# A change to a kernel

A Trainium2 kernel in raw Bass. Each change is traced through the code before it is run; then its result is given, and at the end why.

## The inputs

From the reference program:

~~~python
D_MODEL = 1024
BATCH = 1
SEQ = 512
DEPTH = 1
HEAD_DIM = 64
FOX_HEADS = 6
FOX_WIDTH = FOX_HEADS * HEAD_DIM
POOL_GROUPS = 4
POOL_GROUP_DIM = 64
POOL_WINDOWS = (2, 4, 8, 16)
POOL_WIDTH = POOL_GROUPS * POOL_GROUP_DIM
NSA_HEADS = 6
NSA_KV_HEADS = 2
NSA_REP = NSA_HEADS // NSA_KV_HEADS
NSA_WIDTH = NSA_HEADS * HEAD_DIM
KV_WIDTH = NSA_KV_HEADS * HEAD_DIM
N_BRANCH = 3
CMP_LEN = 32
CMP_STRIDE = 16
CMP_HIDDEN = 256
SEL_BLOCK = 64
SEL_TOPN = 16
WINDOW = 512
FORCE_SCORE = 1.0e4
Q_BLOCK = 128
MIX_WIDTH = FOX_WIDTH + POOL_WIDTH + NSA_WIDTH
IN_SPLITS = (FOX_WIDTH, FOX_WIDTH, FOX_WIDTH, FOX_HEADS, POOL_WIDTH, NSA_WIDTH,
             KV_WIDTH, KV_WIDTH, KV_WIDTH, KV_WIDTH, KV_WIDTH, KV_WIDTH, NSA_HEADS * N_BRANCH)
IN_WIDTH = 3 * FOX_WIDTH + FOX_HEADS + POOL_WIDTH + NSA_WIDTH + 6 * KV_WIDTH + NSA_HEADS * N_BRANCH
MEM_LEN = 256
MEM_HEADS = 4
MEM_HEAD_DIM = D_MODEL // MEM_HEADS
N_GROUPS = 4
EXPERTS_PER_GROUP = 4
FINE_TOP_K = 2
EXPERT_FF = 512
~~~

The reference program's inputs, by name, type and shape:

~~~text
x: float32 [1, 512, 1024]
mem: float32 [1, 256, 1024]
mix_norm_g: float32 [1, 1024]
w_in: float32 [1, 1024, 2584]
fox_forget_b: float32 [1, 6]
pool_w: float32 [1, 4, 64, 64]
pool_scale: float32 [1, 256]
cmp_pe_k: float32 [1, 32, 64]
cmp_pe_v: float32 [1, 32, 64]
cmp_w1_k: float32 [1, 2048, 256]
cmp_w2_k: float32 [1, 256, 64]
cmp_w1_v: float32 [1, 2048, 256]
cmp_w2_v: float32 [1, 256, 64]
nsa_gate_b: float32 [1, 18]
w_out: float32 [1, 1024, 1024]
xattn_norm_g: float32 [1, 1024]
mem_norm_g: float32 [1, 1024]
xattn_wq: float32 [1, 1024, 1024]
xattn_wk: float32 [1, 1024, 1024]
xattn_wv: float32 [1, 1024, 1024]
xattn_wo: float32 [1, 1024, 1024]
ffn_norm_g: float32 [1, 1024]
router_coarse_w: float32 [1, 1024, 4]
router_coarse_b: float32 [1, 4]
router_fine_w: float32 [1, 1024, 16]
router_fine_b: float32 [1, 16]
exp_w_gate: float32 [1, 16, 1024, 512]
exp_w_up: float32 [1, 16, 1024, 512]
exp_w_down: float32 [1, 16, 512, 1024]
final_norm_g: float32 [1024]
~~~

## The kernel

This version passes the check below. Parts that the changes do not touch are left out, as marked.

~~~python
import concourse.bass as bass
from concourse import mybir
from contextlib import ExitStack
F32 = mybir.dt.float32
F32R = mybir.dt.float32r
BF16 = mybir.dt.bfloat16
I32 = mybir.dt.int32
ALU = mybir.AluOpType
ACT = mybir.ActivationFunctionType
AX = mybir.AxisListType
P = 128
D = 1024
KD = D // P
T = 512
NT = T // P
# ... lines 16 to 33 left out
NEXP = 16
# ... lines 35 to 41 left out
RAW = 3
# ... lines 43 to 47 left out
CHUNK = 96
N_CONST, N_CONST2, N_ROWS = 6, 12, 17
SMALL = 64
NOVER = 14
MAXCH = NEXP + NOVER
NLIST = MAXCH + 1
# ... lines 54 to 63 left out
def build(nc, A, C, out):
    O = offsets()
    with ExitStack() as ctx:
# ... lines 67 to 89 left out
        tok = sb("tok", [P, 4, D])
        work = sb("work", [P, 2624])
# ... lines 92 to 108 left out
        ltok = sb("ltok", [P, NLIST], I32)
        lwt = sb("lwt", [P, NLIST])
        xidx = sb("xidx", [P, 1], I32)
# ... lines 112 to 115 left out
        etab = sb("etab", [P, MAXCH + 1], I32)
        tabs = sb("tabs", [P, MAXCH + 4 + NEXP + NT + NLIST + 2 + CHUNK])
        ps = [ctx.enter_context(nc.psum_tensor(f"ps{i}", [P, 512], F32)) for i in range(8)]
        h3d = dram("h3d", [T + P, D])
# ... lines 120 to 155 left out
        X, at = carve(0, NT, D)
# ... lines 157 to 165 left out
        first_hot = work[:, 2096:2096 + NT * CHUNK].rearrange("p (t s) -> p t s", t=NT)
# ... lines 167 to 172 left out
        Pr = [work[:, 512 * b:512 * b + 512] for b in range(3)] + [tok[:, b, 0:512] for b in range(2)]
        PTr = [work[:, 1536 + 512 * b:2048 + 512 * b] for b in range(2)] \
# ... lines 175 to 178 left out
        tri = work[:, 0:T]
        vwT = tok[:, 3, 0:T]
        cw_raw = tok[:, 1, :]
        gtok = work[0:2 * N_CMP, 0:2 * CMP_HID].rearrange("p (k n) -> p k n", k=2)
        wsm = work[:, 1800:1800 + KD * SMALL_W].rearrange("p (k c) -> p k c", k=KD)
        wrt = work[:, 2000:2000 + KD * ROUT_W].rearrange("p (k c) -> p k c", k=KD)
        zT = work[0:2 * SMALL_W, 1280:1280 + T]
        rT = work[0:2 * ROUT_W, 2080:2080 + T]
        UW = T + 16
        bf_stage = work[:, 640:640 + 5 * P]
        cumr = work[0:FOX_H, 1600:1600 + 2 * T].rearrange("p (b t) -> p b t", b=2)
        Ub, Sa, Sb = (work[:, UW * b:UW * (b + 1)] for b in range(3))
        pooled = work[:, 3 * UW:3 * UW + 2 * T].rearrange("p (f t) -> p f t", f=2)
        identb, maskb, maskc, sut, ones = (bfc[:, P * b:P * (b + 1)] for b in range(5))
        invw, corr, pscale = pcon[:, :, 0:1], pcon[:, :, 1:17], pscale_t[:, :].unsqueeze(2)
# ... lines 194 to 204 left out
        gsum = work[0:NB, 512:1024].rearrange("p (k n) -> p k n", k=2)
# ... lines 206 to 212 left out
        xghi, xglo = (w[:, :, 0:CHUNK] for w in xg_wide)
        hehi, helo = (w[:, :, 0:CHUNK] for w in he_wide)
        picked = tok[0:CHUNK, 2, :]
        first_rows = tok[:, 3, 0:8 * CHUNK].rearrange("p (k t) -> p k t", k=8)
        sg, he = work[0:CHUNK, 0:FF], work[0:CHUNK, FF:2 * FF]
# ... lines 218 to 225 stand in the diff
            at += w
        hgrid, tiew, eiota, tokid, cgrid, dummy, siota = cut
        def cols(w, c0, n):
            return w[:, c0:c0 + n].rearrange("(k p) n -> p k n", p=P)
        win, wout = A["w_in"][0], A["w_out"][0]
# ... lines 231 to 412 left out
        pool_chain = sem("pool_chain")
# ... lines 414 to 465 left out
        r_exp = sem("r_exp")
# ... lines 467 to 473 left out
        first_done = sem("first_done")
        list_mm = sem("list_mm")
        list_done = sem("list_done")
        zero_done = sem("zero_done")
        zero_out = sem("zero_out")
        h3_out = [sem(f"h3_out{t}") for t in range(NT)]
# ... lines 480 to 484 left out
        xg_in = sem("xg_in")
# ... lines 486 to 504 left out
        TURNS_KNOWN, PADS_ZERO = 9, 23
# ... lines 506 to 510 left out
        def _(sp):
            def load_piece(n):
                if n >= RAW:
                    sp.wait_ge(lo_done, n - RAW + 1)
                for c0, src in pieces[n]:
                    w = src.shape[2]
                    dst = raw[:, n % RAW, :].rearrange("p (k n) -> p k n", k=src.shape[1])[:, :, c0:c0 + w]
                    sp.dma_start(dst, src).then_inc(raw_full[n % RAW], 16)
            x_t = A["x"][0].rearrange("(t p) d -> t p d", p=P)
            m_t = A["mem"][0].rearrange("(t p) d -> t p d", p=P)
            sp.dma_start(X[:, 0, :], x_t[0]).then_inc(x_full[0], 16)
            sp.dma_start(gbc[:, :], A["mix_norm_g"].to_broadcast([P, D])).then_inc(gain_full, 16)
            load_piece(0)
            for t in range(1, NT):
                sp.dma_start(X[:, t, :], x_t[t]).then_inc(x_full[t], 16)
# ... lines 526 to 552 left out
            for t in range(NT):
                sp.dma_start(X[:, t, :], x_t[t]).then_inc(x_full[t], 16)
# ... lines 555 to 576 left out
            for t in range(NT):
                sp.wait_ge(evac["dve"], evacs(of_piece[ND - 1][t], "dve"))
                sp.dma_start(xod[t * P:(t + 1) * P, :], X[:, t, :]).then_inc(xo_out, 16)
                if t < NT - 1:
                    sp.wait_ge(h_done, N3 + t + 1)
                    sp.dma_start(h3d[t * P:(t + 1) * P, :], H3[:, t, :]).then_inc(h3_out[t], 16)
# ... lines 583 to 589 left out
            sp.dma_start(h3d[(NT - 1) * P:NT * P, :], H3[:, NT - 1, :]).then_inc(h3_out[NT - 1], 16)
            for t in range(NT):
                sp.wait_ge(h3_out[t], 16)
            sp.wait_ge(pick_mm, 2)
            sp.wait_ge(pool_chain, TURNS_KNOWN)
            def expert_of(c):
                return sp.value_load(etab[0:1, bass.ds(c, 1)], min_val=0, max_val=NEXP - 1)
# ... lines 597 to 610 left out
            loops = sp.value_load(etab[0:1, MAXCH:MAXCH + 1], min_val=NSMALL - 2, max_val=(MAXCH - 1) // 2 - 2)
# ... lines 612 to 628 left out
            for t in range(NT):
                sp.dma_start(X[:, t, :], xo_t[t]).then_inc(x_full[t], 16)
# ... lines 631 to 636 left out
        def _(pool):
            pool.memset(half[:, :], -0.5).then_inc(pool_chain, 1)
            pool.memset(spare[:, 0:1], 0.0).then_inc(pool_chain, 1)
            pool.memset(zeroi[:, :], 0).then_inc(pool_chain, 1)
            pool.wait_ge(pool_chain, 3)
# ... lines 642 to 683 left out
            for b in range(2):
                h0, n = 4 * b, (4, 2)[b]
                for part, rows_ in enumerate((q_hi, q_lo)):
                    for r in range(2):
                        at = 64 + 2 * part + r
                        pool.dma_start(qb[b][at:at + 1, 0:n, :], rows_[NSA_H * r + h0:NSA_H * r + h0 + n, :])                            .then_inc(rows_in, 16)
# ... lines 690 to 694 left out
            pool.wait_ge(zero_out, 32)
            table = [P, NEXP, NEXP]
            pool.wait_ge(r_step, 6)
            pool.tensor_tensor(here, here, eiota.unsqueeze(1).to_broadcast(table), ALU.mult).then_inc(pool_chain, 1)
            pool.wait_ge(pool_chain, 4)
            width = NEXP
            n = 4
            while width > 1:
                width //= 2
                dst = here[:, :, 0:width] if width > 1 else who[:, 0:NEXP].unsqueeze(2)
                pool.tensor_tensor(dst, here[:, :, 0:width], here[:, :, width:2 * width], ALU.add).then_inc(pool_chain, 1)
                n += 1
                pool.wait_ge(pool_chain, n)
# ... lines 708 to 735 stand in the diff
                pool.tensor_tensor(yw[0:CHUNK, b:b + 1], lwt[0:CHUNK, bass.ds(c, 1)], spare[0:CHUNK, 0:1], ALU.add)\
# ... lines 737 to 753 stand in the diff
            for m in (mhi, mlo):
                pad = m[:, 0:(KD + KF) * P].rearrange("p (k t) -> p k t", t=P)[:, :, CHUNK:P]
                pool.memset(pad.bitcast(F32), 0.0).then_inc(pool_chain, 1)
            assert n + 3 == PADS_ZERO
            pool.wait_ge(xg_in, 16)
            pool.wait_ge(xg_tp, 4)
            gather(ltok[0:SMALL, 2:3], SMALL)
            loops = pool.value_load(etab[0:1, MAXCH:MAXCH + 1], min_val=NSMALL - 2, max_val=(MAXCH - 1) // 2 - 2)
            def add_rows(j, n, rows_):
                copy_tokens(yidx, rows_, j - 1)
# ... lines 764 to 766 left out
                add(rows_)
            def step(j, parity, ahead, behind):
                pool.wait_ge(xg_in, 16 * j + 16)
                pool.wait_ge(xg_tp, 2 * j + 4)
                copy_tokens(xidx, ahead, j + 2)
                pool.wait_ge(steps, 4 * j)
                pause()
                gather(xidx[0:ahead, :], ahead)
# ... lines 775 to 785 left out
            for r in range(2):
                pool.tensor_tensor(tok_last[0:CHUNK, r:r + 1], ltok[0:CHUNK, bass.ds(last + r, 1)], zeroi[0:CHUNK, :], ALU.add)\
# ... lines 788 to 795 left out
        def _(act):
# ... lines 797 to 808 left out
            def split_expert(m, h=None):
                full, need = moe_full(m)
                act.wait_ge(full, need if h is None else 16 * h + need)
                if m in (4, 6):
                    wait_consumed(act, ND + m % MSPLIT - SPLIT)
                elif m == 5:
                    act.wait_ge(route_mm, 2)
                elif h is None:
                    act.wait_ge(used, m - MSPLIT + 1)
                else:
                    act.wait_ge(used, 6 * h + (m - MRAW))
                a.activation(moe_split(m)[0], moe_raw(m), ACT.Copy).then_inc(hi_done, 5 if m == 4 else 1)
            def square(q, src, dst=None):
                if NT <= q < N3:
                    act.wait_ge(ntp_done, 2 * (q - 1))
                a.activation(tok[:, 2 + q % 2, :] if dst is None else dst, src, ACT.Square, accum_out=stat[:, 0, q:q + 1]).then_inc(ss_done, 1)
            def norm_hi(q, dst, t):
                for b in range(2):
                    act.wait_ge(ntp_done, 2 * q + b + 1)
                    src = ps[4 + 2 * (q % 2) + b][:, :].rearrange("p (k t) -> p k t", k=4)
                    a.activation(dst[:, 4 * b:4 * b + 4, t * P:(t + 1) * P], src, ACT.Copy).then_inc(ntp_hi, 1)
# ... lines 830 to 835 left out
            def heads_out(dst, h0, bank, scale, last_inc=True):
                a.activation(dst[0:64, h0, :], bank[0:64, :], ACT.Copy, scale=scale)
                return a.activation(dst[0:64, h0 + 1, :], bank[64:128, :], ACT.Copy, scale=scale)
            def halves_in(key, idx, bank):
                for e in range(2):
                    rows_ = slice(64 * e, 64 * e + 64)
                    if (key, idx) in (("nq1", 1), ("win", 0)):
                        K_ = KA["s" if key == "nq1" else "w"]
                        a.activation(K_[0:64, e, :], bank[rows_, :], ACT.Copy)
                        ins = a.activation(K_[64:128, e, :], bank[rows_, :], ACT.Copy)
                    else:
                        h = (4 if key == "nq1" else 2 * idx) + e
                        ins = a.activation(QA[rows_, h, :], bank[rows_, :], ACT.Copy, scale=DH ** -0.5)
# ... lines 849 to 1096 left out
            act.dma_start(h3d[T:T + P, :], tok[:, 0, :]).then_inc(zero_out, 16)
            act.dma_start(xod[T:T + P, :], tok[:, 0, :]).then_inc(zero_out, 16)
# ... lines 1099 to 1114 left out
            R = work[:, 0:2048]
            act.wait_ge(r_step, 4)
            a.activation(R[:, 96:112], R[:, 80:96], ACT.Exp).then_inc(r_exp, 1)
            act.wait_ge(r_step, 5)
            a.activation(R[:, 392:396], R[:, 388:392], ACT.Exp).then_inc(r_exp, 1)
# ... lines 1120 to 1202 left out
            def last_hi(r):
                act.wait_ge(used_s, 4 * end + (6 + 2 * r))
                for b in range(2):
                    rows_ = slice(SMALL * b, SMALL * (b + 1))
                    a.activation(y_last[r][rows_, 512 * b:512 * b + 512], ps[4][rows_, :], ACT.Copy).then_inc(y_hi_done, 1)
# ... lines 1208 to 1214 left out
        def _(dve):
# ... lines 1216 to 1221 left out
            def link(ins):
                dve.wait_ge(dch, mark(ins))
# ... lines 1224 to 1241 left out
            def split_expert(m, h=None):
                dve.wait_ge(hi_done, NMP + m - 3 if h is None else 6 * h + (NMP + m - 7))
                hi, lo = moe_split(m)
                v.tensor_tensor(lo, moe_raw(m), hi.bitcast(F32), ALU.subtract).then_inc(lo_done, 5 if m == 4 else 1)
            def by_lane(ap):
                return ap.rearrange("t (q k) -> t q k", k=KD)
            def norm(q, src, dst=None):
                dve.wait_ge(rms_done, q + 1)
                dst = tok[:, 2 + q % 2, :] if dst is None else dst
                gain = gbc[:, :]
                if N3 <= q < N4:
                    dst, src, gain = dst.rearrange("t (k q) -> t q k", k=KD), by_lane(src), by_lane(gain)
                v.scalar_tensor_tensor(dst, src, stat[:, 2, q:q + 1], gain, ALU.mult, ALU.mult).then_inc(h_done, 1)
            def norm_lo(q, dst, hi, t):
                for b in range(2):
# ... lines 1257 to 1259 left out
                    v.tensor_tensor(dst[sl], src, hi[sl].bitcast(F32), ALU.subtract).then_inc(ntp_lo, 1)
# ... lines 1261 to 1263 left out
            def pool_tile(f, bank):
# ... lines 1265 to 1267 left out
                src, dst = Ub, Sa
                width = 1
                spans = {}
                while width < POOL_WINDOWS[2 * f + 1]:
# ... lines 1272 to 1278 left out
                    src, dst = dst, (Sb if dst is Sa else Sa)
# ... lines 1280 to 1313 left out
            def halves_lo(key, idx, bank):
                if (key, idx) == ("nq1", 1):
                    dve.wait_ge(cw_used, NPART)
                for e in range(2):
                    rows_, other = slice(64 * e, 64 * e + 64), slice(64 - 64 * e, 128 - 64 * e)
# ... lines 1319 to 1361 left out
            dve.wait_ge(pool_chain, 3)
# ... lines 1363 to 1390 left out
            v.tensor_tensor(wrt, wrt, gf[:, :].unsqueeze(2).to_broadcast([P, KD, ROUT_W]), ALU.mult).then_inc(scaled_done, 1)
# ... lines 1392 to 1394 left out
            def gate_logits():
# ... lines 1396 to 1407 left out
                v.reciprocal(zz[:, 5, :, FOX_H:], zz[:, 5, :, FOX_H:]).then_inc(gate_done, 1)
# ... lines 1409 to 1412 left out
            for n in range(3, KEY["out0"]):
# ... lines 1414 to 1446 left out
                if ORDER[n] == "fv1":
# ... lines 1448 to 1466 left out
                    v.tensor_tensor(pall, pall, cst[:, 4, :].unsqueeze(2).to_broadcast([P, 2 * HB, CMP_PAD]), ALU.mult)\
# ... lines 1468 to 1470 left out
            def maxes(j):
                for u, i, kind, heads, nb in PA.three_of(j):
                    n, c = len(heads), PA.col(u)
                    dve.wait_ge(PA.scores_done, u + 1)
                    v.tensor_reduce(nmax[:, c:c + n], ps[u % 3][:, 0:P * nb * n].rearrange("p (e k) -> p e k", e=n), AX.X, ALU.max,
                                    negate=True).then_inc(PA.max_done, 1)
            def scales(j):
                for u, i, kind, heads, nb in PA.three_of(j):
                    n, c = len(heads), PA.col(u)
                    dve.wait_ge(PA.exp_done, u + 1)
                    link(v.reciprocal(rden[:, c:c + n], den[:, c:c + n]))
# ... lines 1482 to 1500 left out
            def cross_attention():
                for k in range(PX.STEPS + 1):
                    if PX.has(k):
                        dve.wait_ge(PX.scores_done, k + 1)
                        c = PX.col0 + k
                        v.tensor_reduce(nmax[:, c:c + 1], ps[k % 3][:, 0:MEM], AX.X, ALU.max, negate=True)\
                            .then_inc(PX.max_done, 1)
                    u = k - 1
                    if PX.has(u):
                        c = PX.col0 + u
                        dve.wait_ge(PX.exp_done, u + 1)
                        link(v.reciprocal(rden[:, c:c + 1], den[:, c:c + 1]))
# ... lines 1513 to 1549 left out
            for t in range(NT):
                norm(N2 + t, X[:, t, :])
# ... lines 1552 to 1563 left out
            def norm_last(t):
                norm(N3 + t, X[:, t, :], H3[:, t, :])
# ... lines 1566 to 1574 left out
            R = work[:, 0:2048]
            square_of = [P, NEXP, NEXP]
            before = tok[:, 1, 256:512].rearrange("p (e f) -> p e f", e=NEXP)
            v.tensor_tensor(before, eiota.unsqueeze(1).to_broadcast(square_of), eiota.unsqueeze(2).to_broadcast(square_of),
                            ALU.is_lt).then_inc(r_step, 1)
            turn_of, ends, key, big = R[:, 680:696], R[:, 696:712], R[:, 712:728], R[:, 728:744]
            cap, base, over, exc = R[:, 744:760], R[:, 760:776], R[:, 776:792], R[:, 792:808]
            def r3(at, c, t=NT):
                return R[:, at:at + t * c].rearrange("p (t c) -> p t c", t=t)
            L = r3(0, ROUT_W)
# ... lines 1585 to 1590 stand in the diff
            link(v.tensor_tensor(L, ps[2][:, 0:NT * ROUT_W].rearrange("p (t c) -> p t c", t=NT),
                                 stat[:, 2, N3:N4].unsqueeze(2).to_broadcast([P, NT, ROUT_W]), ALU.mult))
            link(v.tensor_tensor(L, L, rbias[:, :].unsqueeze(1).to_broadcast([P, NT, ROUT_W]), ALU.add))
            Lc, Lf = L[:, :, 0:NGRP], L[:, :, NGRP:]
            sh, ex, cm = r3(80, 4), r3(96, 4), r3(112, 1)
            link(v.tensor_reduce(R[:, 112:116], Lc, AX.X, ALU.max))
# ... lines 1597 to 1601 left out
            link(v.scalar_tensor_tensor(e4, sh, 0.0, tiew[:, :].unsqueeze(1).to_broadcast(bc4), ALU.is_equal, ALU.mult))
            link(v.tensor_reduce(R[:, 136:140], e4, AX.X, ALU.max))
            link(v.tensor_tensor(og, e4, m4.to_broadcast(bc4), ALU.not_equal))
            masked = [r3(160, NEXP), r3(224, NEXP)]
            off = og.unsqueeze(3).to_broadcast([P, NT, NGRP, PER])
# ... lines 1607 to 1610 left out
            tops = [R[:, 288:292], R[:, 304:308]]
            e16 = r3(308, NEXP)
            for b in range(2):
                if b:
                    link(v.scalar_tensor_tensor(masked[1], oh16[0], -1e30, masked[0], ALU.mult, ALU.add))
                top, first = tops[b], R[:, 372:376]
                link(v.tensor_reduce(top, masked[b], AX.X, ALU.max))
                link(v.tensor_tensor(e16, masked[b], top.unsqueeze(2).to_broadcast(b16), ALU.is_equal))
                link(v.tensor_tensor(e16, e16, tie16.unsqueeze(1).to_broadcast(b16), ALU.mult))
                link(v.tensor_reduce(first, e16, AX.X, ALU.max))
                link(v.tensor_tensor(oh16[b], e16, first.unsqueeze(2).to_broadcast(b16), ALU.is_equal))
            ohb = work[:, 2048:2080].bitcast(BF16)
            v.tensor_tensor(ohb, R[:, 400:464], R[:, 464:528], ALU.add).then_inc(onehot_done, 1)
# ... lines 1624 to 1629 stand in the diff
            rank = R[:, 900:964].rearrange("p (t e) -> p t e", t=NT)
            link(v.tensor_copy(rank, ps[1][:, 0:NT * NEXP].rearrange("p (t e) -> p t e", t=NT)))
            for t in range(NT):
                v.tensor_scalar(first_hot[:, t, :], siota, rank[:, t, 0:1], R[:, 636 + t:637 + t],
# ... lines 1634 to 1639 stand in the diff
            link(v.scalar_tensor_tensor(key, eiota, -1.0, key, ALU.mult, ALU.add))
            above = tok[:, 1, 0:n14 * n14].rearrange("p (e f) -> p e f", e=n14)
            place = R[:, 808:808 + n14]
            link(v.tensor_tensor(above, key[:, 2:].unsqueeze(1).to_broadcast([P, n14, n14]),
                                 key[:, 2:].unsqueeze(2).to_broadcast([P, n14, n14]), ALU.is_gt))
            link(v.tensor_reduce(place, above, AX.X, ALU.add))
            link(v.tensor_scalar(big[:, 2:], place, float(NWIDE), None, ALU.is_lt))
# ... lines 1647 to 1655 stand in the diff
            chunks = tok[:, 1, 512:512 + steps7 * NEXP].rearrange("p (e c) -> p e c", e=NEXP)
            link(v.tensor_tensor(chunks, over.unsqueeze(2).to_broadcast([P, NEXP, steps7]),
                                 cgrid[:, NEXP:NEXP + steps7].unsqueeze(1).to_broadcast([P, NEXP, steps7]), ALU.is_gt))
            link(v.tensor_reduce(over, chunks, AX.X, ALU.add))
            ahead = tok[:, 1, 640:640 + NEXP * NEXP].rearrange("p (e f) -> p e f", e=NEXP)
            link(v.tensor_tensor(ahead, before, over.unsqueeze(1).to_broadcast(square_of), ALU.mult))
            link(v.tensor_reduce(exc, ahead, AX.X, ALU.add))
            link(v.tensor_tensor(ends, exc, over, ALU.add))
            v.tensor_tensor(past, ends.unsqueeze(1).to_broadcast([P, NOVER, NEXP]),
                            hgrid[:, 0:NOVER].unsqueeze(2).to_broadcast([P, NOVER, NEXP]), ALU.is_le).then_inc(r_step, 1)
            v.tensor_tensor(more, ends[:, NEXP - 1:NEXP].to_broadcast([P, NOVER // 2]),
                            hgrid[:, 0:NOVER].rearrange("p (i b) -> p i b", b=2)[:, :, 0], ALU.is_gt).then_inc(r_step, 1)
            jump = R[:, 660:676]
            link(v.tensor_scalar(jump, exc, float(SMALL), float(CHUNK * NEXP), ALU.mult, ALU.add))
            link(v.tensor_tensor(jump, jump, cap, ALU.subtract))
            link(v.tensor_scalar(base, turn_of, float(CHUNK), None, ALU.mult))
            link(v.tensor_tensor(jump, jump, base, ALU.subtract))
            slot = R[:, 964:1028].rearrange("p (t e) -> p t e", t=NT)
            tmp = R[:, 1028:1092].rearrange("p (t e) -> p t e", t=NT)
            b16 = [P, NT, NEXP]
            link(v.tensor_tensor(tmp, rank, cap.unsqueeze(1).to_broadcast(b16), ALU.is_ge))
# ... lines 1677 to 1688 stand in the diff
                link(v.tensor_reduce(R[:, 1100 + 4 * b:1104 + 4 * b], tmp, AX.X, ALU.add))
            NC = 2 * NT
            ge = tok[:, 1, 0:NC * (NLIST + 1)].rearrange("p (m c) -> p m c", m=NC)
            B = tok[:, 1, 256:256 + NC * 3 * NLIST].rearrange("p (m b c) -> p m b c", m=NC, b=3)
            at_slot = work[:, 1112:1112 + NC * CHUNK].rearrange("p (m s) -> p m s", m=NC)
            pos = R[:, 1100:1108]
            link(v.tensor_tensor(ge, pos.unsqueeze(2).to_broadcast([P, NC, NLIST + 1]),
                                 cgrid.unsqueeze(1).to_broadcast([P, NC, NLIST + 1]), ALU.is_ge))
            link(v.tensor_tensor(B[:, :, 2, :], ge[:, :, 0:NLIST], ge[:, :, 1:NLIST + 1], ALU.subtract))
            link(v.tensor_reduce(R[:, 1092:1100], ge, AX.X, ALU.add))
            link(v.tensor_scalar(R[:, 850:858], R[:, 1092:1100], float(-NEXP - 1), None, ALU.add))
            link(v.scalar_tensor_tensor(R[:, 1092:1100], R[:, 1092:1100], -float(CHUNK), pos, ALU.mult, ALU.add))
            link(v.tensor_scalar(R[:, 850:858], R[:, 850:858], 0.0, float(CHUNK - SMALL), ALU.max, ALU.mult))
            link(v.scalar_tensor_tensor(R[:, 1092:1100], R[:, 1092:1100], float(CHUNK), R[:, 850:858], ALU.add, ALU.add))
            bl = [P, NC, NLIST]
            for b in range(2):
                m = slice(NT * b, NT * (b + 1))
                v.tensor_tensor(B[:, m, 0, :], B[:, m, 2, :], tokid.unsqueeze(2).to_broadcast([P, NT, NLIST]),
                                ALU.mult).then_inc(hot_done, 1)
            v.tensor_tensor(B[:, :, 1, :], B[:, :, 2, :], R[:, 548:556].unsqueeze(2).to_broadcast(bl), ALU.mult)\
                .then_inc(hot_done, 1)
            v.tensor_tensor(at_slot, siota.unsqueeze(1).to_broadcast([P, NC, CHUNK]),
                            R[:, 1092:1100].unsqueeze(2).to_broadcast([P, NC, CHUNK]), ALU.is_equal).then_inc(hot_done, 1)
            def xg_lo_out(n):
                for b in range(2):
# ... lines 1714 to 1721 stand in the diff
            v.tensor_copy(lwt[0:CHUNK, :], found[:, NLIST:2 * NLIST]).then_inc(list_done, 1)
            dve.wait_ge(route_done, 1)
            v.memset(sg, 0.0).then_inc(he_done, 1)
            dve.wait_ge(he_done, 1)
            lanes = "s (q k) -> s q k"
# ... lines 1727 to 1738 left out
                dve.wait_ge(he_tp, 2 * h + (1 + n // 2))
                v.scalar_tensor_tensor(he[0:SMALL, :].rearrange(he_lanes, k=KF), sg[0:SMALL, :].rearrange(lanes, k=KF),
                                       yw[0:SMALL, b:b + 1], ps[7][0:SMALL, :].rearrange(lanes, k=KF), ALU.mult, ALU.mult)\
                    .then_inc(he_done, 1)
            def he_lo_out(n):
# ... lines 1744 to 1749 stand in the diff
            dve.wait_ge(silu_done, 1)
            dve.wait_ge(used, 4)
            dve.wait_ge(yw_done, 1)
            v.scalar_tensor_tensor(he.rearrange(he_lanes, k=KF), sg.rearrange(lanes, k=KF), yw[0:CHUNK, 0:1],
                                   ps[1][0:CHUNK, :].rearrange(lanes, k=KF), ALU.mult, ALU.mult).then_inc(he_done, 1)
            split_expert(7)
            he_lo_out(1)
            loops = dve.value_load(etab[0:1, MAXCH:MAXCH + 1], min_val=NSMALL - 2, max_val=(MAXCH - 1) // 2 - 2)
            split_expert(8)
            split_expert(9)
            gated(1, 8, 1)
            split_expert(RING + 2, 0)
            he_lo_out(2)
            split_expert(RING + 3, 0)
            with dve.Fori(0, loops + 1) as h:
                small_gated(h)
                xg_lo_out(2 * h + 4)
                for m in (4, 5, 6, 7):
                    split_expert(RING + m, h)
                gated(2 * h + 3, 6 * h + 16, 1)
                he_lo_out(h + 3)
                for m in (2, 3):
                    split_expert(RING + m, h + 1)
# ... lines 1773 to 1775 left out
            link(v.tensor_tensor(grid, cgrid[:, 0:6].unsqueeze(2).to_broadcast([P, 6, CHUNK]),
                                 siota[:, :].unsqueeze(1).to_broadcast([P, 6, CHUNK]), ALU.add))
# ... lines 1778 to 1780 left out
            for r in range(2):
                v.tensor_scalar(last_hot[r], tok[:, 3, 0:T], tok_f[:, r:r + 1], None, ALU.is_equal)\
                    .then_inc(last_hot_done, 1)
            for r in range(2):
                for b in range(2):
                    rows_, other = slice(SMALL * b, SMALL * (b + 1)), slice(SMALL - SMALL * b, 2 * SMALL - SMALL * b)
                    half_ = slice(512 * b, 512 * b + 512)
                    dve.wait_ge(y_hi_done, 2 * r + b + 1)
                    v.tensor_tensor(y_last[r][other, half_], ps[4][rows_, :], y_last[r][rows_, half_].bitcast(F32),
                                    ALU.subtract).then_inc(y_lo_done, 1)
            def add_last(p):
# ... lines 1792 to 1794 left out
                for b in range(2):
                    ins = v.tensor_tensor(X[:, t, 512 * b:512 * b + 512], ps[sum_bank[t] + b][:, :],
                                          X[:, t, 512 * b:512 * b + 512], ALU.add)
# ... lines 1798 to 1801 left out
            for p in range(NT):
                norm(N4 + p, X[:, LAST_TILES[p], :], tok[:, p, :])
# ... lines 1804 to 1806 left out
        def _(pe):
            mm = nc.tensor.matmul
            def three(out_, ahi_, alo_, bhi_, blo_, first, last):
                mm(out_, ahi_, bhi_, start=first, stop=False)
                mm(out_, ahi_, blo_, start=False, stop=False)
                return mm(out_, alo_, bhi_, start=False, stop=last)
            def part(i):
# ... lines 1814 to 1819 left out
                for j in range(4):
                    x = blk[kv][:, 4 * q + j, :]
                    first, end = q == 0 and j == 0, q == 3 and j == 3
                    if end:
                        mm(bank[0:NB, 0:CMP_HID], x[:, 0:NB], lo[:, j, :], start=False, stop=False)
                    ins = mm(bank[0:64 + NB, 0:CMP_HID], x[:, 0:64 + NB], hi[:, j, :], start=first, stop=end)
                    if not end:
                        ins = mm(bank[0:NB, 0:CMP_HID], x[:, 0:NB], lo[:, j, :], start=False, stop=False)
                ins.then_inc(cw_used, 1)
            def dense(n, only=range(NT)):
# ... lines 1830 to 1837 left out
                for g in of_piece[n]:
# ... lines 1839 to 1891 left out
                    if (ORDER[n], idx) == ("win", 0):
                        pe.wait_ge(csub_done, 2)
                        pe.wait_ge(pooled_done, 2)
                        for f in range(2):
                            mm(ps[6 + f][:, :], wpool[:, f, :], pooled[:, f, :], start=True, stop=True).then_inc(mix_mm, 1)
# ... lines 1897 to 2082 left out
            def cross_attention(k0, k1):
                for k in range(k0, k1):
                    cross_transposes(k - PX.LAG_T)
                    if PX.has(k):
# ... lines 2087 to 2091 left out
                        for e in range(2):
                            ins = mm(ps[k % 3][:, 0:MEM], QTx[:, 2 * h + e, i * P:(i + 1) * P], KTm[:, 2 * h + e, :],
# ... lines 2094 to 2143 left out
            for t in range(1, NT):
                norm_transposes(N3 + t, X[:, t, :])
# ... lines 2146 to 2155 left out
            ohb = work[:, 2048:2080].bitcast(BF16).rearrange("p (t e) -> p t e", t=NT)
            for t in range(NT):
                for s in range(t + 1):
                    ins = mm(ps[1][:, NEXP * t:NEXP * (t + 1)], ones if s < t else sut, ohb[:, s, :],
                             start=(s == 0), stop=(s == t))
            ins.then_inc(rank_mm, 1)
            for s in range(NT):
                ins = mm(ps[2][:, 0:NEXP], ones, ohb[:, s, :], start=(s == 0), stop=(s == NT - 1))
            ins.then_inc(rank_mm, 1)
            pe.wait_ge(h_done, N4 - 1)
            def pick(t, b):
                return mm(ps[4 + b][0:CHUNK, :], first_hot[:, t, :], H3[:, t, 512 * b:512 * b + 512],
# ... lines 2168 to 2172 left out
                                              ident[0:CHUNK, 0:CHUNK])
                ins.then_inc(xg_tp, 1)
            for t in range(NT):
                pe.wait_ge(first_done, t + 1)
                if t == NT - 1:
# ... lines 2178 to 2183 stand in the diff
                    pe.wait_ge(picked_out, 1)
                    picked_transposes(0)
                ins = pick(t, 1)
            ins.then_inc(pick_mm, 1)
            B = tok[:, 1, 256:256 + 2 * NT * 3 * NLIST].rearrange("p (m b) -> p m b", m=2 * NT)
            at_slot = work[:, 1112:1112 + 2 * NT * CHUNK].rearrange("p (m s) -> p m s", m=2 * NT)
            def lists():
                pe.wait_ge(hot_done, 4)
                for m in range(2 * NT):
                    ins = mm(ps[7][0:CHUNK, 0:3 * NLIST], at_slot[:, m, :], B[:, m, :], start=(m == 0), stop=(m == 2 * NT - 1))
                ins.then_inc(list_mm, 1)
# ... lines 2195 to 2209 left out
            def small_in(h, g0=RING - 2, u0=RING):
                for half_ in range(2):
# ... lines 2212 to 2215 left out
                    for k in range(KF):
                        kk = KF * half_ + k
                        mm(ps[7][0:SMALL, :], xs[:, kk, :], u_[:, k, :], start=kk == 0, stop=kk == KD - 1)
                        ins = mm(ps[7][SMALL:2 * SMALL, :], xs[:, kk, :], g_[:, k, :], start=kk == 0, stop=kk == KD - 1)
                    ins.then_inc(used_s, 1)
            def small_down(h, m=RING + 8):
                for half_ in range(2):
# ... lines 2223 to 2225 left out
                    for k in range(2):
                        kk = 2 * half_ + k
                        for c in range(2):
                            ins = mm(ps[4][SMALL * c:SMALL * (c + 1), :], hs[:, kk, :], w[:, k, c, :],
# ... lines 2230 to 2255 left out
            for m in range(4):
                pe.wait_ge(first_in, min(m, 1) + 1)
                if m == 3:
                    pe.wait_ge(xg_in, 16)
# ... lines 2260 to 2263 left out
                for kk in range(KF):
# ... lines 2265 to 2268 left out
                    ins = mm(ps[m // 2][0:CHUNK, :], first_rows[:, at, :], plain[:, kk, :], start=(at == 0), stop=(at == KD - 1))
# ... lines 2270 to 2273 left out
            loops = pe.value_load(etab[0:1, MAXCH:MAXCH + 1], min_val=NSMALL - 2, max_val=(MAXCH - 1) // 2 - 2)
            pe.wait_ge(pool_chain, PADS_ZERO)
# ... lines 2276 to 2285 left out
            pe.wait_ge(xg_in, 32)
            small_xs_transposes()
            pe.wait_ge(he_lo, 1)
            for m in range(2):
                pe.wait_ge(lo_done, NMP + 5 + m)
# ... lines 2291 to 2297 stand in the diff
                small_in(h)
                pe.wait_ge(xg_in, 32 * h + 48)
                if last:
                    small_xs_transposes()
                else:
# ... lines 2303 to 2309 left out
            def big_turn(h):
# ... lines 2311 to 2318 left out
                pe.wait_ge(xg_in, 32 * h + 64)
# ... lines 2320 to 2335 left out
            def place_rows(t, r):
                for b in range(2):
                    pe.wait_ge(y_lo_done, 2 * r + b + 1)
                    ins = mm(ps[sum_bank[t] + b][:, :], last_hot[r][:, t * P:(t + 1) * P], y_last[r][:, 512 * b:512 * b + 512],
# ... lines 2340 to 2356 left out
def constants():
# ... lines 2358 to 2364 left out
    bf = np.concatenate([np.eye(P), np.where(i[None, :] <= i[:, None], 0, neg), maskc.reshape(P, -1),
                         i[:, None] < i[None, :], np.ones((P, P))], axis=1).astype(f)
# ... lines 2367 to 2376 left out
    row = np.concatenate([np.arange(MAXCH), [4, 3, 2, 1], np.arange(NEXP)]).astype(f)
    tabs = np.concatenate([np.repeat(row[None], P, 0), tok_, np.repeat(CHUNK * np.arange(NLIST + 1)[None], P, 0),
                           T + i[:, None], np.repeat(i[None, :CHUNK], P, 0)], axis=1).astype(f)
# ... lines 2380 to 2402 left out
~~~

## The check

Each version is built for the chip and then run in the instruction-level simulator with its race detector on. The run must end, and the outputs must be finite and agree with the reference within bounds. A version can fail by a data race, a semaphore race, a deadlock, NaN or inf, wrong values, a read of memory that it has not written, or a refusal by the build. The simulator fills memory that was never written with NaN and refuses most reads of bytes that still belong to an earlier tile.

## Change 1, to the kernel above

~~~diff
--- before.py
+++ after.py
@@ -218,8 +218,11 @@
         xs = work[:, 2 * FF:2 * FF + KD * SMALL].rearrange("p (k t) -> p k t", k=KD)
         hs = work[:, 3 * FF:3 * FF + KF * SMALL].rearrange("p (k t) -> p k t", k=KF)
         here = tok[:, 0, 0:NEXP * NEXP].rearrange("p (c e) -> p c e", c=NEXP)
-        past = tok[:, 0, 256:256 + NOVER * NEXP].rearrange("p (i e) -> p i e", i=NOVER)
-        who, more = tok[:, 0, 512:512 + MAXCH], tok[:, 0, 576:576 + NOVER // 2]
+        past = tok[:, 3, 768:768 + NOVER * NEXP].rearrange("p (i e) -> p i e", i=NOVER)
+        second_hot = tok[:, 0, 600:600 + NT * CHUNK].rearrange("p (t s) -> p t s", t=NT)
+        tok_one = work[:, 1880:1880 + 2 * NT].rearrange("p (t b) -> p t b", t=NT)
+        who, more = tok[:, 0, 512:512 + NEXP], tok[:, 3, 1008:1008 + NOVER // 2]
+        who_over = tok[:, 3, 992:992 + NOVER]
         at, cut = 0, []
         for w in (MAXCH, 4, NEXP, NT, NLIST + 1, 1, CHUNK):
             cut.append(tabs[:, at:at + w])
@@ -708,28 +711,34 @@
             pool.tensor_copy(etab[:, 0:NEXP], who[:, 0:NEXP]).then_inc(pool_chain, 1)
             n += 1
             assert n == TURNS_KNOWN
+            def gather(rows_, n):
+                pool.indirect_dma_start(tok[0:n, 0, :], None, h3d,
+                                        bass.IndirectOffsetOnAxis(ap=rows_, axis=0),
+                                        bounds_check=T - 1, oob_is_err=False).then_inc(xg_in, 16)
+            for t in range(NT):
+                pool.wait_ge(h3_out[t], 16)
+            pool.wait_ge(list_done, 1)
+            gather(xidx[0:CHUNK, :], CHUNK)
             pool.wait_ge(r_step, 8)
             width = NEXP
             while width > 1:
                 width //= 2
-                dst = past[:, :, 0:width] if width > 1 else who[:, NEXP:MAXCH].unsqueeze(2)
+                dst = past[:, :, 0:width] if width > 1 else who_over.unsqueeze(2)
                 pool.tensor_tensor(dst, past[:, :, 0:width], past[:, :, width:2 * width], ALU.add).then_inc(pool_chain, 1)
                 n += 1
                 pool.wait_ge(pool_chain, n)
-            pool.tensor_scalar(who[:, NEXP:MAXCH], who[:, NEXP:MAXCH], float(NEXP - 1), None, ALU.min).then_inc(pool_chain, 1)
+            pool.tensor_scalar(who_over, who_over, float(NEXP - 1), None, ALU.min).then_inc(pool_chain, 1)
             half_n = NOVER // 2
             n += 1
             pool.wait_ge(pool_chain, n)
-            pool.tensor_copy(etab[:, NEXP:MAXCH], who[:, NEXP:MAXCH]).then_inc(pool_chain, 1)
+            pool.tensor_copy(etab[:, NEXP:MAXCH], who_over).then_inc(pool_chain, 1)
             for a in range(1, half_n):
                 pool.tensor_tensor(more[:, 0:1], more[:, 0:1], more[:, a:a + 1], ALU.add).then_inc(pool_chain, 1)
                 n += 1
                 pool.wait_ge(pool_chain, n + 1)
             pool.tensor_scalar(etab[:, MAXCH:MAXCH + 1], more[:, 0:1], float(NSMALL - 2), None, ALU.add).then_inc(route_done, 1)
-            for t in range(NT):
-                pool.wait_ge(h3_out[t], 16)
             pool.wait_ge(xo_out, 16 * NT)
-            pool.wait_ge(list_done, 2)
+            pool.wait_ge(list_done, 3)
             def copy_tokens(dst, rows_, c):
                 pool.tensor_tensor(dst[0:rows_, :], ltok[0:rows_, bass.ds(c, 1)], zeroi[0:rows_, :], ALU.add).then_inc(steps, 1)
             def copy_weights(c, b):
@@ -737,17 +746,12 @@
                     .then_inc(yw_done, 1)
             def pause():
                 pool.tensor_tensor(spare[:, 1:2], spare[:, 0:1], spare[:, 0:1], ALU.add).then_inc(steps, 1)
-            def gather(rows_, n):
-                pool.indirect_dma_start(tok[0:n, 0, :], None, h3d,
-                                        bass.IndirectOffsetOnAxis(ap=rows_, axis=0),
-                                        bounds_check=T - 1, oob_is_err=False).then_inc(xg_in, 16)
             def add(n):
                 pool.indirect_dma_start(xod, bass.IndirectOffsetOnAxis(ap=yidx[0:n, :], axis=0),
                                         tok[0:n, 2, :], None, bounds_check=T - 1, oob_is_err=False,
                                         compute_op=ALU.add).then_inc(y_out, 16)
             pool.memset(spare[:, 1:2], 0.0).then_inc(steps, 3)
             pool.wait_ge(route_done, 1)
-            gather(ltok[0:CHUNK, 1:2], CHUNK)
             for c in range(2):
                 copy_weights(c, c)
             pool.wait_ge(used, 2)
@@ -1585,6 +1589,8 @@
             tie16 = R[:, 2000:2000 + NEXP]
             v.tensor_scalar(tie16, eiota, -1.0, float(NEXP), ALU.mult, ALU.add).then_inc(r_step, 1)
             v.memset(big[:, 0:2], 1.0)
+            v.tensor_copy(tok_one[:, :, 0], tokid)
+            v.memset(tok_one[:, :, 1], 1.0)
             v.tensor_copy(turn_of[:, 0:2], eiota[:, 0:2]).then_inc(r_step, 1)
             dve.wait_ge(logits_done, 1)
             dve.wait_ge(rms_done, N4)
@@ -1624,6 +1630,14 @@
             v.tensor_tensor(R[:, 388:392], tops[1], tops[0], ALU.subtract).then_inc(r_step, 1)
             oh0 = [R[:, 400 + 64 * b:464 + 64 * b].rearrange("p (t e) -> p t e", t=NT)[:, :, 0] for b in range(2)]
             link(v.tensor_tensor(R[:, 636:640], oh0[0], oh0[1], ALU.add))
+            oh1 = [R[:, 400 + 64 * b:464 + 64 * b].rearrange("p (t e) -> p t e", t=NT)[:, :, 1] for b in range(2)]
+            link(v.tensor_tensor(R[:, 656:660], oh1[0], oh1[1], ALU.add))
+            dve.wait_ge(r_exp, 2)
+            link(v.tensor_reduce(R[:, 540:544], ex, AX.X, ALU.add))
+            link(v.tensor_scalar(R[:, 544:548], R[:, 392:396], 1.0, None, ALU.add))
+            link(v.tensor_tensor(R[:, 540:544], R[:, 540:544], R[:, 544:548], ALU.mult))
+            link(v.reciprocal(R[:, 548:552], R[:, 540:544]))
+            link(v.tensor_tensor(R[:, 552:556], R[:, 548:552], R[:, 392:396], ALU.mult))
             dve.wait_ge(rank_mm, 2)
             cnt = R[:, 560:576]
             nov = [R[:, 576 + 16 * b:592 + 16 * b] for b in range(2)]
@@ -1634,6 +1648,10 @@
                                 ALU.is_equal, ALU.mult).then_inc(first_done, 1)
             v.tensor_copy(cnt, ps[2][:, 0:NEXP]).then_inc(first_done, 1)
             norm_last(3)
+            dve.wait_ge(zero_out, 32)
+            for t in range(NT):
+                v.tensor_scalar(second_hot[:, t, :], siota, rank[:, t, 1:2], R[:, 656 + t:657 + t],
+                                ALU.is_equal, ALU.mult).then_inc(first_done, 1)
             dve.wait_ge(first_done, NT + 1)
             n14 = NEXP - 2
             link(v.tensor_scalar(key, cnt, float(NEXP), float(NEXP), ALU.mult, ALU.add))
@@ -1647,9 +1665,12 @@
             link(v.tensor_scalar(place, place, 2.0, 2.0 - 2 * NWIDE, ALU.mult, ALU.add))
             link(v.scalar_tensor_tensor(turn_of[:, 2:], big[:, 2:], float(2 * NWIDE + 1), place, ALU.mult, ALU.add))
             link(v.tensor_scalar(turn_of[:, 2:], turn_of[:, 2:], float(NEXP - 1), None, ALU.min))
-            dve.wait_ge(zero_out, 32)
             v.tensor_tensor(here, turn_of.unsqueeze(1).to_broadcast(square_of), hgrid[:, 0:NEXP].unsqueeze(2).to_broadcast(square_of),
                             ALU.is_equal).then_inc(r_step, 1)
+            dve.wait_ge(list_mm, 1)
+            link(v.tensor_scalar(R[0:CHUNK, 860:861], ps[7][0:CHUNK, 129:130], -1.0, 1.0, ALU.mult, ALU.add))
+            v.scalar_tensor_tensor(xidx[0:CHUNK, :], R[0:CHUNK, 860:861], dummy[0:CHUNK, :], ps[7][0:CHUNK, 128:129],
+                                   ALU.mult, ALU.add).then_inc(list_done, 1)
             link(v.tensor_scalar(cap, big, float(CHUNK - SMALL), float(SMALL), ALU.mult, ALU.add))
             link(v.scalar_tensor_tensor(over, cnt, float(CHUNK * NEXP), cap, ALU.add, ALU.subtract))
             steps7 = T // SMALL - 1
@@ -1677,12 +1698,6 @@
             link(v.tensor_tensor(tmp, tmp, jump.unsqueeze(1).to_broadcast(b16), ALU.mult))
             link(v.tensor_tensor(slot, rank, base.unsqueeze(1).to_broadcast(b16), ALU.add))
             link(v.tensor_tensor(slot, slot, tmp, ALU.add))
-            dve.wait_ge(r_exp, 2)
-            link(v.tensor_reduce(R[:, 540:544], ex, AX.X, ALU.add))
-            link(v.tensor_scalar(R[:, 544:548], R[:, 392:396], 1.0, None, ALU.add))
-            link(v.tensor_tensor(R[:, 540:544], R[:, 540:544], R[:, 544:548], ALU.mult))
-            link(v.reciprocal(R[:, 548:552], R[:, 540:544]))
-            link(v.tensor_tensor(R[:, 552:556], R[:, 548:552], R[:, 392:396], ALU.mult))
             for b in range(2):
                 link(v.tensor_tensor(tmp, slot, R[:, 400 + 64 * b:464 + 64 * b].rearrange("p (t e) -> p t e", t=NT),
                                      ALU.mult))
@@ -1714,8 +1729,7 @@
                     dve.wait_ge(xg_hi, n + b - 1)
                     v.tensor_tensor(xglo[:, 4 * b:4 * b + 4, :], ps[2 + b][:, 0:4 * CHUNK].rearrange("p (k t) -> p k t", k=4),
                                     xghi[:, 4 * b:4 * b + 4, :].bitcast(F32), ALU.subtract).then_inc(xg_lo, 1)
-            split_expert(4)
-            dve.wait_ge(list_mm, 1)
+            dve.wait_ge(list_mm, 2)
             none, found = tok[0:CHUNK, 1, 0:NLIST], ps[7][0:CHUNK, :]
             link(v.tensor_scalar(none, found[:, 2 * NLIST:3 * NLIST], -1.0, 1.0, ALU.mult, ALU.add))
             v.scalar_tensor_tensor(ltok[0:CHUNK, :], none, dummy[0:CHUNK, :], found[:, 0:NLIST], ALU.mult, ALU.add).then_inc(list_done, 1)
@@ -1744,6 +1758,7 @@
                 dve.wait_ge(he_hi, n)
                 v.tensor_tensor(helo, ps[6][:, 0:KF * CHUNK].rearrange("p (k t) -> p k t", k=KF), hehi.bitcast(F32),
                                 ALU.subtract).then_inc(he_lo, 1)
+            split_expert(4)
             split_expert(5)
             split_expert(6)
             xg_lo_out(2)
@@ -2178,6 +2193,10 @@
                     pe.wait_ge(h_done, N4)
                 ins = pick(t, 0)
             ins.then_inc(pick_mm, 1)
+            pe.wait_ge(first_done, 2 * NT + 1)
+            for t in range(NT):
+                ins = mm(ps[7][0:CHUNK, 128:130], second_hot[:, t, :], tok_one[:, t, :], start=(t == 0), stop=(t == NT - 1))
+            ins.then_inc(list_mm, 1)
             for t in range(NT):
                 if t == 2:
                     pe.wait_ge(first_done, NT + 1)
@@ -2291,7 +2310,7 @@
                 down_piece(8 + m, m, 4)
             pe.wait_ge(he_done, 3)
             he_transposes()
-            pe.wait_ge(list_done, 2)
+            pe.wait_ge(list_done, 3)
             def small_turn(h, last=False):
                 pe.wait_ge(xs_done, h + 1)
                 pe.wait_ge(he_done, 2 * h + 2)
~~~

### Trace

1. The hunks, in order.
- Views: `past` moves to tok[:,3,768:992], `who_over` is tok[:,3,992:1006] and `more` is tok[:,3,1008:1015]. `who` shrinks to tok[:,0,512:528]. New are `second_hot` at tok[:,0,600:984] and `tok_one` at work[:,1880:1888].
- Pool: `gather` and the four `h3_out` waits move ahead of `r_step` 8. The first gather uses `xidx` after `list_done` 1. The late wait becomes `list_done` 3.
- Pool: the old first gather through `ltok[0:CHUNK, 1:2]` goes.
- DVE: it fills `tok_one`, computes R[:,656:660], and moves the gate weights (R[:,540:556]) earlier. It adds four `second_hot` writes with `first_done`, moves the `zero_out` wait, and writes R[:,860:861] and `xidx` from ps[7] columns 128:130.
- DVE: `list_mm` becomes 2, and `split_expert(4)` moves below `route_done`.
- PE: four matmuls into ps[7][0:96,128:130], with one more `list_mm`; its `list_done` wait becomes 3.

2. Space. `past` takes 14*16 = 224 columns, 768 to 992, followed by `who_over` to 1006 and `more` to 1015, all below 1024. `first_rows` is tok[:,3,0:768], so they are disjoint. `square` may write a whole tok slot 3, but DVE passes `dve.wait_ge(rms_done, N4)` before it writes `past`. `second_hot` ends at 600+384 = 984; `here` is 0:256 and `who` 512:528. `at_slot` ends at 1112+768 = 1880, exactly where `tok_one` begins; `tie16` begins at 2000 and `first_hot` at 2096. Closed for the printed views.

3. `tok_one` has no increment of its own. Does PE see it? It precedes `turn_of` and the nine `first_done` increments in DVE's queue, and PE waits `first_done, 2 * NT + 1` = 9. The Trainium skill calls the DVE queue strict FIFO, with the next op not starting until the pipe empties, so the ninth increment follows both writes. Closed.

4. `first_done` counts. `first_hot` gives 1 to 4, `cnt` gives 5, and `second_hot` gives 6 to 9. PE's waits of t+1 and 5 keep their meaning, since one engine increments in order. DVE waits for 5 before using `cnt`. Closed.

5. Earlier gate weights. `dve.wait_ge(r_exp, 2)` needs ACT's second exp, which needs `r_step` 5. The increments are `before` 1, `tie16` 2, `turn_of` 3, then 4 for the first exp, and 5 at R[:,388:392], just above. What ACT does in lines 1099 to 1114 is left out. R[:,548:556] is not rewritten by printed lines before `B` reads it; `cnt` starts at 560. Does R[:,656:660] meet `jump`? That starts at 660. Closed on the printed lines.

6. Values of `xidx`. For expert 1, turn 1, the rank below 96 is the slot. `second_hot[p,t,s]` is 1 when rank equals s and the token chose expert 1. The matmul sums the token id into column 128 and a presence flag into column 129. `(1 - flag) * dummy + id` gives the token or T+i, the same formula `ltok` column 1 uses with base 96. Empty rows exceed `bounds_check=T - 1` and leave finite values in tok slot 0. The STT has one PSUM input, and its partitions start at 0. Closed.

7. ps[7]. The new group has start at t=0 and stop at t=3. `lists()` later starts another group in the same bank, after `hot_done` 4. DVE increments `hot_done` after its `xidx` reads of ps[7], so read and write are ordered. The bank of `picked_transposes` lies in lines left out, so nothing is concluded from it. `list_mm` reaches 1 then 2, both from PE in order. Closed for the printed users.

8. `list_done`: `xidx` 1, `ltok` 2, `lwt` 3. Pool waits 3 before it uses the lists, and PE waits 3 before `small_in` writes ps[7] again. `pool_chain`: n is 9 at `TURNS_KNOWN`, 13 after four halvings, 14 after the min, 20 after six sums; 20+3 = 23 = `PADS_ZERO`. Closed.

9. Could Pool, DVE and PE wait in a ring? DVE waits `list_mm` 1; PE needs `first_done` 9 and `h_done` N4, both already issued by DVE, so that closes. Pool needs `list_done` 1 and `h3_out`, then `r_step` 8, and gives `route_done`; DVE now needs `route_done` before `split_expert(4)`. A ring arises if SP needs that split before its last `h3d` store. Lines 555 to 576 and 583 to 589 are left out and bear on this; no finding rests on them.

10. The early gather writes tok[0:96,0,0:1024]. Which accesses of those bytes must end first?
- Zero DMAs: `pool.wait_ge(zero_out, 32)` came earlier.
- `second_hot`: PE reads, then `list_mm` 1, DVE, `list_done` 1, Pool. Ordered.
- `here`: written by DVE before `r_step` 6, reduced by Pool through waits 5, 6, 7 and 8. Ordered.
- `who`: the last halving writes it at `pool_chain` 8, and Pool waits 8. Then `pool.tensor_copy(etab[:, 0:NEXP], who[:, 0:NEXP]).then_inc(pool_chain, 1)` reads tok[:,0,512:528] and gives 9.

11. Does anything wait for 9 before the gather? The next Pool lines are the assert, `pool.wait_ge(h3_out[t], 16)`, `pool.wait_ge(list_done, 1)` and the gather. `h3_out` comes from SP stores that stand before SP's own `pool.wait_ge`-side wait `sp.wait_ge(pool_chain, TURNS_KNOWN)`. `list_done` 1 comes from DVE after `list_mm` 1; that chain goes through PE's `first_done` and holds no printed wait on `pool_chain` 9. Pool's own next wait on `pool_chain` is 10, inside the halving loop, after the gather.

12. Does Pool's queue order close it? The Trainium skill's page on the GPSIMD engine says consecutive Pool instructions are not a barrier between the Q7 cores, and that completion gates only what waits on the instruction's semaphore. The DMA page has a pair of Q7 cores generate the descriptors, after which SDMA engines write on their own. No wait shows that core 5, for partitions 80 to 95, has finished reading `who` when a row of h3d lands there. In the version before, the gather stood after waits for `pool_chain` up to 21 and `route_done`, so this read was covered. The move drops that cover.

13. Correction of a wording in step 11: the SP line is simply `sp.wait_ge(pool_chain, TURNS_KNOWN)`, and it follows the stores. The finding is unchanged.

14. Later uses: `xidx` is rewritten in `step` only after `xg_in` 16*j+16, past the first gather. `past`, `who_over` and `more` now lie outside slot 0, so the later halvings do not meet the gather.

15. Weighing. Values, counts and PSUM use close. The unordered pair is the `who` read by the copy to `etab` against the gather's write of tok[0:96,0,512:528]. In time the copy is short and the waits in between are long, so values would probably survive, but no semaphore orders the two. Second is the possible ring through the left-out SP lines. The forecast is a data race, with some doubt whether the detector takes Pool's issue order as ordering the earlier read.

Verdict before the run: it fails with a data race (chance of passing: 42 in 100).

### Result

The version failed with a data race.

~~~text
RaceCondition: Single-core race (core 0)
WRITE(tok) without proper synchronization with prior op READ(tok) which is Pool instruction #81, but this WRITE is only synchronized with Pool instructions through #80. The current op is SDMA packets on SWDGE queue 0 (qPoolDynamic) engines 0,1,2,3,4,5,6,7,8,9,10,11,12,13,14,15 (#35 on engine 0).
Prior Instruction I-708 :  PL TensorCopy wait:S[pool_chain]>=8 out=[dt.int32@etab_set:[[31, 128], [1, 16]]] in=[dt.float32@tok_set+512:[[4096, 128], [1, 16]]]  update:S[pool_chain]++1
Current Instruction I-716 :  PL DMACopy out=[dt.float32@tok_set:[[4096, 96], [1, 1024]]] in=[dt.float32@h3d_set:[[1024, 640], [1, 1024]], dt.int32@xidx_set:[[1, 96], [1, 1]], R[Pool_val_511_714]] queue=qPoolDynamic mode=Copy oob_is_err=False cce_op=AluOpType.bypass single_packet=False ant_dge_precooked=False  update:S[xg_in]+=16
~~~

## Trying a fix

Steps 10 to 12 found this. I-708, Pool instruction #81, reads `tok_set+512` after `pool_chain` 8 and gives 9. I-716 is the first gather, writing 1024 columns of slot 0, synchronized only through #80. A wait for 9 directly before that gather supplies the missing order.

~~~diff
--- before.py
+++ after.py
@@ -719,4 +719,5 @@
                 pool.wait_ge(h3_out[t], 16)
             pool.wait_ge(list_done, 1)
+            pool.wait_ge(pool_chain, TURNS_KNOWN)
             gather(xidx[0:CHUNK, :], CHUNK)
             pool.wait_ge(r_step, 8)
~~~

The copy to `etab` gives the ninth `pool_chain` increment, so `TURNS_KNOWN` orders its read of `who` before the gather. All nine increments precede the wait in Pool's queue, so no count changes and no new ring arises. The halvings of `here` are already covered by waits up to 8. What remains is a fault hidden behind the first one, in left-out users of ps[7] or tok, or a ring through SP; a pass is more likely. Chance of passing: 77 in 100.

The patched version passed the check.

The pass confirms that the wait for 9 orders the copy's read before the gather, and that no ring or second fault shows in the simulator; the patched version was not run on a chip. The patch cures the fault. It gives up only the overlap of that copy with the gather and keeps the early gather. The forecast's remark on left-out users of ps[7] and tok was a guess.

## Why change 1 failed

The Trainium skill's GPSIMD page gives the rule: completion gates what waits on an instruction's semaphore, and it does not hold back the next Pool instruction. Before the change, the `pool_chain` waits of the halving loop, from 10 upward, covered the copy's increment. The printed `value_load` lines read `etab` in partition 0 alone; the failing version was not run on a chip.

The trace in hindsight. The forecast was right, and steps 10 to 12 decided it. Recounted, they hold: the `who` read gives 9, and nothing printed waits for 9 before the gather.

The other numbers recount as well: n is 9 after the copy, then 13, 14 and 20, and 20+3 = 23; `past` is 768 to 992, `second_hot` 600 to 984, and `at_slot` ends at 1880. Step 13 repairs step 11's garbled wording.

Step 3 reaches an order that the pass bears out in the simulator, but its reason is too strong. The gap between two Vector instructions is no fence for the data, and an instruction that is not held starts before the earlier one has finished. An empty pipe is therefore not what shows that the writes of `tok_one` have landed.

Step 9's possible ring rested on left-out lines. The patched version keeps that order apart from one wait on Pool's own increments, so the ring is absent in the simulator. Steps 2, 5 and 7 were closed only for printed lines; the pass shows no fault there in the simulator.

To carry over. When a DMA is moved earlier, list every instruction that touches its destination bytes, those of the issuing engine included, and check that the semaphore waits or explicit drains before the DMA cover the completion of each. Here the last such Pool instruction gives 9, and the waits reached only 8.
